# A change to a kernel

A Trainium2 kernel in Tile. Each change is traced through the code before it is run; then its result is given, and at the end why.

## The inputs

From the reference program:

~~~python
D_MODEL = 1024
BATCH = 1
SEQ = 1024
DEPTH = 2
GRID_W = 64
CTX_LEN = 256
W_CONV = D_MODEL
W_LRU = D_MODEL
W_EVEN = W_CONV + W_LRU
N_LRU_HEADS = 8
LRU_HEAD_DIM = W_LRU // N_LRU_HEADS
CONV_WIDTH = 31
CONV_PAD = (15, 15)
SHORT_CONV_WIDTH = 4
SHORT_CONV_PAD = (2, 1)
LRU_C = 8.0
W_POOL = 2 * D_MODEL
POOL_WINDOWS = (2, 4, 8, 16)
N_POOL_GROUPS = len(POOL_WINDOWS)
POOL_GROUP_DIM = W_POOL // N_POOL_GROUPS
N_EVEN = (DEPTH + 1) // 2
N_ODD = DEPTH // 2
RMS_EPS = 1e-6
LN_EPS = 1e-5
kernel_name = "hybrid_conv_rglru_pool_prefix_dit"
_drawn_inputs = setup_inputs
def setup_inputs(seed: int = 0) -> dict:
    key = jax.random.key(seed)
    ks = jax.random.split(key, 32)
    f32 = jnp.float32
    def nrm(k, shape, s):
        return s * jax.random.normal(k, shape, f32)
    ua = jax.random.uniform(ks[20], (N_EVEN, 2, W_LRU), f32, 0.9, 0.999)
    pa = ua ** (1.0 / LRU_C)
    lam = jnp.log(pa) - jnp.log1p(-pa)
    return {
        "x": nrm(ks[0], (BATCH, SEQ, D_MODEL), 1.0),
        "c": nrm(ks[1], (BATCH, D_MODEL), 1.0),
        "ctx": nrm(ks[2], (BATCH, CTX_LEN, D_MODEL), 1.0),
        "c_ctx": nrm(ks[3], (D_MODEL,), 1.0),
        "norm_g": 1.0 + nrm(ks[4], (DEPTH, D_MODEL), 0.1),
        "mod_w": nrm(ks[5], (DEPTH, D_MODEL, 3 * D_MODEL), 0.5 * D_MODEL ** -0.5),
        "mod_b": nrm(ks[6], (DEPTH, 3 * D_MODEL), 0.02),
        "ev_w_in": nrm(ks[7], (N_EVEN, D_MODEL, 3 * W_CONV + 2 * W_LRU), D_MODEL ** -0.5),
        "ev_conv_w": nrm(ks[8], (N_EVEN, CONV_WIDTH, W_CONV), CONV_WIDTH ** -0.5),
        "ev_conv_b": nrm(ks[9], (N_EVEN, W_CONV), 0.02),
        "ev_ln_g": 1.0 + nrm(ks[10], (N_EVEN, W_CONV), 0.1),
        "ev_ln_b": nrm(ks[11], (N_EVEN, W_CONV), 0.02),
        "ev_sconv_w": nrm(ks[12], (N_EVEN, SHORT_CONV_WIDTH, W_LRU), SHORT_CONV_WIDTH ** -0.5),
        "ev_sconv_b": nrm(ks[13], (N_EVEN, W_LRU), 0.02),
        "ev_w_r": nrm(ks[14], (N_EVEN, 2, N_LRU_HEADS, LRU_HEAD_DIM, LRU_HEAD_DIM), LRU_HEAD_DIM ** -0.5),
        "ev_b_r": nrm(ks[15], (N_EVEN, 2, W_LRU), 0.02),
        "ev_w_i": nrm(ks[16], (N_EVEN, 2, N_LRU_HEADS, LRU_HEAD_DIM, LRU_HEAD_DIM), LRU_HEAD_DIM ** -0.5),
        "ev_b_i": nrm(ks[17], (N_EVEN, 2, W_LRU), 0.02),
        "ev_lam": lam,
        "ev_w_out": nrm(ks[18], (N_EVEN, W_EVEN, D_MODEL), W_EVEN ** -0.5),
        "od_w_in": nrm(ks[21], (N_ODD, D_MODEL, 2 * W_POOL), D_MODEL ** -0.5),
        "od_w_grp": nrm(ks[22], (N_ODD, N_POOL_GROUPS, POOL_GROUP_DIM, POOL_GROUP_DIM), POOL_GROUP_DIM ** -0.5),
        "od_scale": 1.0 + nrm(ks[23], (N_ODD, W_POOL), 0.1),
        "od_w_out": nrm(ks[24], (N_ODD, W_POOL, D_MODEL), W_POOL ** -0.5),
        "final_g": 1.0 + nrm(ks[25], (D_MODEL,), 0.1),
    }
def setup_inputs(seed=0):
    import zlib
    import numpy as np
    out = dict(_drawn_inputs(seed))
    spreads = {}
    factors = {'ctx': 9.584,
     'ev_conv_b': 8.0,
     'ev_ln_g': 6.256,
     'ev_ln_b': 32.485,
     'ev_b_r': 51.438,
     'ev_b_i': 25.016,
     'od_scale': 3.492}
    for name, (base, spread) in spreads.items():
        noise = np.random.default_rng([zlib.crc32(name.encode()), seed]).standard_normal(out[name].shape)
        drawn = base * np.exp(spread * noise) if base else spread * noise
        out[name] = __import__('jax').numpy.asarray(drawn.astype(out[name].dtype))
    for name, factor in factors.items():
        out[name] = (out[name] * factor).astype(out[name].dtype)
    return out
~~~

## The kernel

This version passes the check below. Parts that the changes do not touch are left out, as marked.

~~~python
from contextlib import ExitStack, nullcontext
import numpy as np
import concourse.bass as bass
import concourse.tile as tile
from concourse import mybir
from concourse._compat import with_exitstack
F32 = mybir.dt.float32
F32R = mybir.dt.float32r
AF = mybir.ActivationFunctionType
ALU = mybir.AluOpType
PSUM = bass.MemoryType.PSUM
P = 128
S = 1024
C = 256
E = C + S
D = 1024
KT = D // P
H = 512
HALF = (slice(0, H), slice(H, S))
# ... lines 20 to 41 left out
def body(ctx, tc, xT, ctxT, cc, ccol, modT, modW, win, gw, wout, wu, grp, wg, wo1, small, edge, ident, outT):
    nc = tc.nc
    mult, add, sub = ALU.mult, ALU.add, ALU.subtract
    base = ctx.enter_context(tc.tile_pool(name="base", bufs=1))
# ... lines 46 to 52 left out
    dram = ctx.enter_context(tc.tile_pool(name="dram", bufs=1, space=bass.MemoryType.DRAM))
    wfold = [dram.tile([4, P, KT, P], F32, tag=f"wfold{g}", name=f"wfold{g}") for g in range(4)]
    yb_raw = [dram.tile([P, S], F32, tag=f"yb_raw{j}", name=f"yb_raw{j}") for j in range(KT)]
    y_raw = [{n: dram.tile([P, 2 * S], F32, tag=f"y_{n}_{p}", name=f"y_{n}_{p}") for n in BOPS} for p in range(2)]
    x1_part = [dram.tile([P, S], F32, tag=f"x1_part{j}", name=f"x1_part{j}") for j in range(KT)]
    def dtile(name, dt=F32):
        return dpool.tile([P, S], dt, tag="d", name=name)
    def xtile(name, dt=F32):
        return xpool.tile([P, S], dt, tag="x", name=name)
# ... lines 62 to 67 left out
    def wide(name):
        return pc.tile([P, S], F32, tag="xb", name=name)
# ... lines 70 to 189 left out
    m1 = base.tile([P, 1, 3 * KT], F32, name="m1")
# ... lines 191 to 236 left out
    with ExitStack() as sctx:
# ... lines 238 to 284 left out
        def fold_copy(n, s):
            if s == 0:
                outs[n] = fpool.tile([P, S], F32, tag="fo", name=f"fo_{n}").rearrange("p (m s c) -> p m s c", s=2, c=P)
# ... lines 288 to 601 left out
    us = []
# ... lines 603 to 618 left out
    def conv(j):
        acc_, late = banks(f"conv{j}", 0)
        ue, uo = us[j][:, 0::2], us[j][:, 1::2]
# ... lines 622 to 660 left out
    def ln_sums():
        for j in range(summed[0], ended[0]):
            for h in range(2):
                first = us[0][:, HALF[h]] if j == 1 else lnacc[h][:, :H]
                vec(nc.vector.tensor_tensor, out=lnacc[h][:, :H], in0=first, in1=us[j][:, HALF[h]], op=add)
        summed[0] = max(summed[0], ended[0])
    def edge_sum(j):
        vec(nc.vector.scalar_tensor_tensor, out=edge_junk, in0=us[j][:, 1::2][:, H - 8 :], scalar=-1.0,
            in1=taps[:, j, 0:16:2], op0=mult, op1=mult, accum_out=edges[:, j : j + 1])
    def spread_sum():
        j = spread_[0]
        edge_sum(j)
        vec(nc.vector.tensor_tensor, out=cL[:, HALF[j % 2]], in0=us[j][:, 1::2], in1=us[j][:, 0::2], op=add)
# ... lines 674 to 693 left out
    with ExitStack() as actx:
# ... lines 695 to 761 left out
        for j in range(KT):
# ... lines 763 to 819 left out
            us.append(u)
# ... lines 821 to 915 left out
    def d2tile(name, dt=F32):
        return d2pool.tile([P, S], dt, tag="d2", name=name)
# ... lines 918 to 1088 left out
    def ln_square(j, h):
        v = us[j][:, HALF[h]]
        vec(nc.vector.tensor_tensor, out=v, in0=v, in1=lnmu[h], op=sub)
        if j == 0:
            act(lnsq[h], v, AF.Square)
        else:
            lsq[j, h] = ttile(f"lsq{j}_{h}")
            act(lsq[j, h], v, AF.Square)
    def ln_add(j, h):
        if j > 0:
            vec(nc.vector.tensor_tensor, out=lnacc[h][:, :H] if j == KT - 1 else lnsq[h],
                in0=lnsq[h], in1=lsq.pop((j, h)), op=add)
    lnrt, lnr = {}, {}
    def ln_root(h, parts):
        ps, lnr[h] = banks(f"ms_ln{h}", h)
        mean(ps, parts)
        lnrt[h] = ttile(f"sq_ln{h}")
        act(lnrt[h], ps, AF.Sqrt, bias=eps_l)
    def ln_scale(h):
        vec(nc.vector.reciprocal, out=lnr[h], in_=lnrt[h])
        for j in range(KT):
            v = us[j][:, HALF[h]]
            vec(nc.vector.tensor_tensor, out=v, in0=v, in1=lnr[h], op=mult)
    def ln_silu(j, h):
        v = us[j][:, HALF[h]]
        act(v, v, AF.Silu, bias=col(O_L4 + j), scale=col(O_LNG + j))
    wob_ps = {}
    for m in range(KT):
        w = gws[KT + m]
        wob_ps[m] = [psum(f"wob{m}_{h}") for h in range(2)]
        steps = [mm3_fixed(wob_ps[m][h], w, (bh, bl), HALF[h]) for h in range(2)]
        if m == 0:
            for h in range(2):
                for _ in range(KT - 1):
                    next(steps[h])
        for h in range(2):
            all_of(steps[h])
            if (m, h) == (KT - 2, 0):
                while ended[0] < KT:
                    fill(1)
                ln_sums()
                for q, parts in enumerate([mean_parts(lnacc[q][:, :H], f"mu{q}") for q in range(2)]):
                    ln_mean(q, parts)
            elif m >= KT - 2:
                q = m - KT + 2
                for j in range(KT) if (m, h) != (KT - 1, 1) else ():
                    ln_square(j, q)
                    if j > 1:
                        ln_add(j - 2, q)
                if (m, h) != (KT - 1, 1):
                    for j in (KT - 2, KT - 1):
                        ln_add(j, q)
                    lnparts = mean_parts(lnacc[0][:, :H], "ln0") if q == 0 else lnparts
                else:
                    ln_root(0, lnparts)
                    lnparts = mean_parts(lnacc[1][:, :H], "ln1")
            wob_evict(m, h)
            fill(7)
            ln_sums()
        gb_weights(KT + m + 2)
    gaps = {}
    def ga_product(j, w, h):
        gaps[j, h] = psum(f"ga{j}_{h}")
        all_of(mm3_fixed(gaps[j, h], w, (hh, hl), HALF[h]))
    def ga_silu(j, h):
        act(gaps[j, h], gaps[j, h], AF.Silu)
    def ga_evict(j, h):
        v = us[j][:, HALF[h]]
        vec(nc.vector.tensor_tensor, out=v, in0=v, in1=gaps[j, h], op=mult)
    for n, j in enumerate((0, KH)):
        for h in range(2):
            ga_product(j, gws[2 * KT + n], h)
            if (n, h) == (0, 1):
                ln_root(1, lnparts)
    for h in range(2):
        ga_silu(0, h)
        ln_scale(h)
        for j in (0, KH, 1, KH + 1, 2, KH + 2, 3, KH + 3):
            ln_silu(j, h)
        ga_evict(0, h)
    for h in range(2):
# ... lines 1170 to 1175 stand in the diff
            for k in range(KT):
                for n in (k, KT + k):
                    raw = ttile(f"mod1_{n}_{q}")
                    nc.sync.dma_start(raw, modT[1, n, :, HALF[q]])
                    nc.vector.scalar_tensor_tensor(out=raw, in0=raw, scalar=1.0, in1=cH, op0=mult, op1=mult,
                                                   accum_out=m1p[:, n, q : q + 1])
                    if q:
                        nc.vector.scalar_tensor_tensor(out=m1[:, 0, n : n + 1], in0=m1p[:, n, 0:1],
                                                       scalar=m1p[:, n, 1:2], in1=col(O_MB + 3 * KT + n),
                                                       op0=add, op1=add)
                if q:
                    mod_scale(m1, a1, 1, k)
                yield
    mods = mod_halves()
    ring_n = 0
    def ring_w(name):
        nonlocal ring_n
        tag = ("wh", "wl", "d", "d")[ring_n % 4]
        ring_n += 1
        return dtile(name, F32R) if tag == "d" else wpool.tile([P, D], F32R, tag=tag, name=name)
    def wo_weights(m):
        return wquad([wout[m + i, 0] for i in range(2)], f"woa{m}", ring_w, mid=last_split if m == 2 else None)
    wo_ops = {}
    wo_steps = wquad_steps(wo_ops, [wout[i, 0] for i in range(2)], "woa0", ring_w)
    ya = {}
    for name in BOPS[:4]:
        operand(ya, name, d2tile, "ya")
    kept = {name: [] for name in BOPS[4:]}
    for i in range(KH):
        (b11, b12), (b21, b22) = [[us[j][:, h] for h in HALF] for j in (i, KH + i)]
        t1, t2, t3, t4 = b11, ttile(f"yat2_{i}"), b12, b21
        for j in (i, KH + i):
            if i:
                w = wload(win[2 * KT + j], f"ga{j}", nc.gpsimd)
            if j == KT - 1:
                next(wo_steps)
            for h in range(2):
                if i:
                    ps = psum(f"ga{j}_{h}")
                    mm3(ps, w, (hh, hl), HALF[h])
                    nc.scalar.activation(ps, ps, AF.Silu)
                    v = us[j][:, HALF[h]]
                    nc.vector.tensor_tensor(out=v, in0=v, in1=ps, op=mult)
                if h == 0:
                    split_op(ya, "b11" if j == i else "b21", i, us[j][:, HALF[0]])
            if j == i:
                nc.vector.tensor_tensor(out=t1, in0=b12, in1=b11, op=sub)
                split_op(ya, "t1", i, t1)
        nc.vector.tensor_tensor(out=t2, in0=b22, in1=t1, op=sub)
        t2_low = split_op(ya, "t2", i, t2)[1]
        nc.vector.tensor_tensor(out=t3, in0=b22, in1=b12, op=sub)
        nc.vector.tensor_tensor(out=t4, in0=b21, in1=t2, op=sub)
        for name, v in zip(BOPS[4:], (t3, b22, t4)):
            kept[name].append(v)
        for _ in range((4, 6, 0, 0)[i]):
            next(mods)
    all_of(wo_steps)
    w0 = tuple(wo_ops[n] for n in range(1, 8))
    def split_kept(name):
        for i in range(KH):
            split_op(ya, name, i, kept[name][i])
    for name in BOPS[4:]:
        operand(ya, name, dtile, "ya")
        if name != "t4":
            with tc.issue_after(t2_low.ins):
                split_kept(name)
    def last_split():
        with tc.issue_after(parted[1].ins):
            split_kept("t4")
    x1 = [None] * KT
    squared, added = [None], [None]
    nacc = [atile("n1acc0"), atile("n1acc1")]
    def square_acc(acc_, v, first, name):
        if first:
            nc.scalar.activation(acc_, v, AF.Square)
        else:
            q = ttile(name)[:, : v.shape[-1]]
            squared[0] = nc.scalar.activation(q, v, AF.Square)
            added[0] = nc.vector.tensor_tensor(out=acc_, in0=acc_, in1=q, op=add)
    copied_, kept_out = [None], []
# ... lines 1256 to 1278 left out
            put(1, 1, c, 0)
            if kept_out:
                stores(kept_[0], len(kept_out))
        if pend is not None:
            pend()
        linked(b, p6, ops["t2"], False, False)
        with tc.high_priority(offset=EVAC):
            put(0, 1, b, 0)
        linked(a, p2, ops["b21"], False, True)
        with tc.issue_after(evac.ins):
            nxt_ = ahead()
        with tc.high_priority(offset=EVAC):
            put(0, 0, a, None)
        def run(name):
            n, p, ps = dict(t3=(1, p7, b), b22=(0, p3, c))[name]
            linked(ps, p, ops[name], False, name == "b22")
            with tc.high_priority(offset=EVAC):
                put(n, 1, ps, 1)
        for name in order:
            run(name)
        def last():
            linked(b, p4, ops["t4"], False, True)
            with tc.high_priority(offset=EVAC):
                put(1, 0, b, None)
        return nxt_, (last if len(order) == 2 else (lambda: run("t3"), last))
    def woa(m, w, ahead, pend):
        for q in range(2):
            x1[m + q] = xtile(f"x1_{m + q}")
        def put(i, h, x, part):
            v, dr = x1[m + i][:, HALF[h]], x1_part[m + i][:, HALF[h]]
            if part != 1:
                nc.sync.dma_start(v, dr)
            nc.vector.scalar_tensor_tensor(out=v, in0=x, scalar=m0[:, 0, 2 * KT + m + i : 2 * KT + m + i + 1],
                                           in1=v, op0=mult, op1=add)
            if part != 0:
                if m < KT - 4 or (m == KT - 4 and (i, h) == (0, 0)):
                    nc.sync.dma_start(dr, v)
                else:
                    late.append((dr, v))
                    if wlate:
                        late_stores()
                square_acc(nacc[h][:, :H], v, (m, i) == (0, 0), f"n1q{m}_{i}_{h}")
        return quad_linked(w, f"woa{m}", ya, put, ahead, {0: ("b22",), KT - 2: ("t3", "b22")}.get(m, ("b22", "t3")),
                           pend, m % 4 == 2)
    late, wlate, g2, w2 = [], [], [], []
    def late_stores():
        while late:
            with tc.issue_after(wlate[0].ins):
                nc.sync.dma_start(*late.pop(0))
    W2 = [None, None, dtile, dtile]
    def w_raw(g, kp, out, eng=nc.gpsimd, low=None):
        raw = wpool.tile([P, D], F32, tag="wr", name=f"wr_wu_{g}_{kp}")
        d = nc.sync.dma_start(raw, wu[g, kp])
        if out is None:
            hi, lo = [wpool.tile([P, D], F32R, tag=v, name=f"{v}_wu_{g}_{kp}") for v in ("wh", "wl")]
        else:
            hi, lo = [out(f"{v}_wu_{g}_{kp}", F32R) for v in ("wh", "wl")]
        split_held(raw, hi, lo, eng, low)
        return d, (hi, lo)
    def woa_ahead(m):
        w = wo_weights(m + 2) if m < KT - 2 else None
        for _ in range((0, 4, 2, 0)[m // 2]):
            next(mods)
        if m == KT - 4:
            sel2.append(hpool.tile([P, H], F32R, tag="cH", name="sel2"))
            selector(sel2[0], nc.gpsimd)
        if m == KT - 2:
            with ExitStack() as octx:
                for v in parted:
                    octx.enter_context(tc.issue_after(v.ins))
                g2.append(fold_in(2, d2tile, d2tile))
                octx.enter_context(tc.issue_after(graws[2].ins))
                for kp in range(2):
                    d, w_ = w_raw(2, kp, W2[kp], nc.vector)
                    w2.append(w_)
            wlate.append(d)
            late_stores()
        return w
    sel2 = []
    last_ = None
# ... lines 1359 to 1364 stand in the diff
    with tc.issue_after(squared[0].ins):
        nc.scalar.activation(hpool.tile([P, 1], F32, name="spare"), eps_r, AF.Sqrt)
    def mmo(*args, **kw):
        return on("pe", nc.tensor.matmul, *args, **kw)
    def fold_run(g, kp, gs, w):
        for ps, a, b, start, stop in fold_steps(g, kp, gs, w, vtile):
            mmo(ps, a, b, start=start, stop=stop)
    for kp in range(2, 4):
        w2.append(w_raw(2, kp, W2[kp], (nc.vector, nc.gpsimd)[kp - 2], added[0])[1])
    fold_run(2, 0, g2[0], w2[0])
    ms_n = wide("ms_n")[:, : 2 * P]
    with tc.high_priority(offset=EVAC):
        row_sums(ms_n, nacc, mmo)
        root = ttile("rt_n")[:, : 2 * P]
        rooted = nc.scalar.activation(root, ms_n, AF.Sqrt, bias=eps_r)
        nc.vector.reciprocal(root, root)
        nparts = tpool.tile([P, 2, 2 * P], F32R, tag="t", name="hl_n")
        nc.vector.tensor_copy(out=nparts[:, 0], in_=root)
        halved = nc.vector.tensor_tensor(out=nparts[:, 1], in0=root, in1=nparts[:, 0].bitcast(F32), op=sub)
    g3 = fold_in(3, d2tile, wr_tile, rooted, halved)
    w3 = [w_raw(3, kp, dtile, low=halved)[1] for kp in range(2)]
    fold_run(2, 1, g2[0], w2[1])
    rs = banks("rs", 0)
    with tc.high_priority(offset=EVAC):
        row_spread(rs, sel2[0], nparts, mmo)
    idD = hpool.tile([P, H], F32, tag="cH", name="idD")[:, :P]
    nc.sync.dma_start(idD, ident)
    for kp in range(2, 4):
        fold_run(2, kp, g2[0], w2[kp])
    for kp in range(2):
        fold_run(3, kp, g3, w3[kp])
    def ring_x(name):
        return xpool.tile([P, S], F32R, tag="x", name=name)
    first_ring = iter(["wh", "wl", "wh", "wl"])
    def ring_first(name):
        tag = next(first_ring, None)
        return dtile(name, F32R) if tag is None else wpool.tile([P, D], F32R, tag=tag, name=name)
    def v_weights(m, ring, **kw):
        return wquad([wfold[(m + i) // 4][(m + i) % 4].rearrange("p k c -> p (k c)") for i in range(2)], f"v{m}", ring, **kw)
    bx = {}
    def split_x(name, i, src, shift, eng):
        hi, lo = bx[name]
        if shift is None:
            split(src, hi[i], lo[i], eng)
        else:
            high = nc.scalar.activation(hi[i], src, AF.Identity, bias=shift)
            nc.vector.scalar_tensor_tensor(out=lo[i], in0=src, scalar=shift, in1=hi[i].bitcast(F32), op0=add, op1=sub)
            return high
    def scaled(h, k):
        v = x1[k][:, HALF[h]]
        nc.vector.scalar_tensor_tensor(out=v, in0=v, scalar=a1[:, 0, k : k + 1], in1=rs[h], op0=mult, op1=mult)
        return v
    def shift(k):
        return m1[:, 0, k : k + 1]
    for name in ("b11", "b21"):
        operand(bx, name, dtile, "x")
    for name in ("t2", "t1", "t3", "b22"):
        operand(bx, name, d2tile, "x")
    operand(bx, "t4", dtile, "x")
    for i in range(KH):
        highs = split_x("b11", i, scaled(0, i), shift(i), None)
    with tc.issue_after(highs.ins):
        for kp in range(2, 4):
            w3.append(w_raw(3, kp, dtile)[1])
    for kp in range(2, 4):
        fold_run(3, kp, g3, w3[kp])
    xt = [(atile if i < 2 else ttile)(f"xt3_{i}")[:, :H] for i in range(KH)]
    xs = [block_sums(x1[i][:, HALF[0]], scaled(1, i), scaled(0, KH + i), scaled(1, KH + i), xt[i], nc.vector, False)
          for i in range(KH)]
    wv0 = v_weights(0, ring_first, hold=subbed[0])
    for i in range(KH):
        split_x("t1", i, xs[i]["t1"], None, nc.vector)
    def split_row(name):
        for i in range(KH):
            split_x(name, i, xs[i][name], dsh[:, i : i + 1] if name == "t3" else shift(KH + i), None)
    for name, ahead in (("t2", -3), ("b21", -2)):
        with tc.issue_after(folded[ahead].ins):
            split_row(name)
    def last_operands():
        for name in ("t3", "b22"):
# ... lines 1445 to 1500 left out
    def y_operand(ops, part, name, raw_tile, alloc, later=None, hold=None):
        hi, lo = [], []
        for q in range(2):
# ... lines 1504 to 1508 left out
            d = nc.sync.dma_start(r, y_raw[part][name][:, q * S : (q + 1) * S])
# ... lines 1510 to 1526 left out
    def wo_ring(tags):
        def ring(name):
# ... lines 1529 to 1531 left out
            if tag == "x":
                return xpool.tile([P, S], F32R, tag="x", name=name)
# ... lines 1534 to 1540 left out
    for m in range(0, NK, 2):
# ... lines 1542 to 1582 left out
        elif m <= KT:
            n = 2 * KT + m - 2
            for q in range(2):
                raw = dtile(f"mod1_{n + q}")
                nc.sync.dma_start(raw, modT[1, n + q])
                mod_tile(m1, 1, n + q, raw, (cL2,), raw)
# ... lines 1589 to 1620 left out
    def gated(k, v, x):
        return nc.vector.scalar_tensor_tensor(out=v, in0=x, scalar=m1[:, 0, 2 * KT + k : 2 * KT + k + 1],
# ... lines 1623 to 1674 left out
    def x2_load(m):
        with tc.issue_after(loaded[0].ins):
            for k in (m, m + 1):
                x1[k] = (xtile if k < KH else dtile)(f"x2_{k}")
                nc.sync.dma_start(x1[k], x1_part[k])
    x2_load(0)
    def wo1_put(m):
        def put(i, h, x, part):
            v = x1[m + i][:, HALF[h]]
# ... lines 1684 to 1751 left out
    def square(k, cols, alloc=ttile):
        q = alloc(f"fq{k}_{cols.start}")[:, : cols.stop - cols.start]
        t("act", nc.scalar.activation, q, x1[k][:, cols], AF.Square) if alloc is not ttile else \
            nc.scalar.activation(q, x1[k][:, cols], AF.Square)
# ... lines 1756 to 1760 left out
    def last_half0(m, w, ahead=None, pend=None):
        p1, p2, p3, p4, p5, p6, p7 = w
        a, d, b = psum(f"qa_l{m}"), psum(f"qd_l{m}"), psum(f"qb_l{m}")
        (x0, x1_), (y0, y1) = [[x1[m + i][:, h] for h in HALF] for i in range(2)]
# ... lines 1765 to 1806 left out
    part = (slice(H, H + H // 2), slice(H + H // 2, S))
# ... lines 1808 to 1817 left out
    def gate(k, cols, x):
        t("dve", gated, k, x1[k][:, cols], x)
# ... lines 1820 to 1843 left out
    def out(cols, by_pool, by_vec, v, rr):
# ... lines 1845 to 1849 left out
        for k in by_pool:
            t("pool", nc.gpsimd.tensor_tensor, out=piece(k), in0=x1[k][:, cols], in1=rr, op=mult)
        def vec():
            k = by_vec.pop(0)
            t("dve", nc.vector.scalar_tensor_tensor, out=piece(k), in0=x1[k][:, cols],
# ... lines 1855 to 1866 left out
    t("dve", gated, m + 1, x1[m + 1][:, HALF[1]], s5)
# ... lines 1868 to 1925 left out
def layout(i):
# ... lines 1927 to 1973 left out
    return {
        "xT": f(x.T.reshape(KT, P, S)),
# ... lines 1976 to 1991 left out
def kernel(**inputs):
# ... lines 1993 to 1998 left out
    args.append(nc.dram_tensor("outT", (KT, P, S), F32, kind="ExternalOutput").ap())
# ... lines 2000 to 2003 left out
    return np.ascontiguousarray(out.reshape(D, S).T).reshape(1, S, D)
~~~

## The check

Each version is built for the chip and then run in the instruction-level simulator with its race detector on. The run must end, and the outputs must be finite and agree with the reference within bounds. A version can fail by a data race, a semaphore race, a deadlock, NaN or inf, wrong values, a read of memory that it has not written, or a refusal by the build. The simulator fills memory that was never written with NaN and refuses most reads of bytes that still belong to an earlier tile. Tile gives a tile its slot at its first write; tiles of one tag take their slots in the order in which the code first writes them, while other ready work may be reordered; a deadlock over slots is found when the kernel is built. The race detector takes semaphore waits and drains, with what follows from them, as order. Queue order serves between TensorE's matmuls and transposes, except in the row-tile case below; on another engine it does not order a compute instruction's write after an earlier compute instruction's read, whatever the distance. It also counts as data races, when nothing orders them, two engines on one PSUM bank and 32-partition quadrant, reads included; two matmuls from different row tiles of one tiling mode into one bank and quadrant; and two Pool instructions in which different Q7 cores both read or both write the same 16 partitions, the cores being counted from each operand's start partition. A wait on an engine's compute instruction covers its earlier compute instructions. Most reads of SBUF or PSUM bytes last written under another tensor's name are refused, padding included.

## Change 1, to the kernel above

~~~diff
--- before.py
+++ after.py
@@ -1170,6 +1170,9 @@
         ga_silu(KH, h)
         ga_evict(KH, h)
     fixed[0] = False
+    for n in range(8):
+        dbg = dram.tile([P, S], F32, tag=f"dbgu{n}", name=f"dbgu{n}")
+        nc.sync.dma_start(dbg, us[n])
     def mod_halves():
         for q in range(2):
             load_c(0, cH, HALF[q])
@@ -1359,6 +1362,14 @@
     for m in range(0, KT, 2):
         w0, last_ = woa(m, w0, lambda: woa_ahead(m), last_)
     last_()
+    for n in range(8):
+        dbg = dram.tile([P, S], F32, tag=f"dbgx{n}", name=f"dbgx{n}")
+        nc.sync.dma_start(dbg, x1[n])
+    for n in range(2):
+        dbg = dram.tile([P, H], F32, tag=f"dbgn{n}", name=f"dbgn{n}")
+        nc.sync.dma_start(dbg, nacc[n][:, :H])
+    dbg = dram.tile([P, 3*KT], F32, tag=f"dbgm0", name=f"dbgm0")
+    nc.sync.dma_start(dbg, m1[:, 0, :])
     dsh = hpool.tile([P, KH], F32, name="dsh")
     nc.vector.tensor_tensor(out=dsh, in0=m1[:, 0, KH:KT], in1=m1[:, 0, 0:KH], op=sub)
     last["pe"], linked_[0] = linked_[0], None
~~~

### Trace

1. The diff in order.
   - Hunk 1, after `fixed[0] = False`: eight DRAM tiles `dbgu0` to `dbgu7`, [128, 1024] F32, each filled by a sync DMA from `us[n]`.
   - Hunk 2a, after `last_()`: eight DRAM tiles `dbgx{n}`, filled from `x1[n]`.
   - Hunk 2b: `dbgn0` and `dbgn1`, [128, 512], from `nacc[n][:, :H]`.
   - Hunk 2c: `dbgm0`, [128, 24], from `m1[:, 0, :]`. No SBUF or PSUM tile is added, and semaphores are left to Tile.

2. Names and slots. The pool `dram` has bufs=1 and every new tag is distinct. The new bytes are 8 × 512 KiB, 8 × 512 KiB, 2 × 256 KiB and 12 KiB, about 8.5 MiB of HBM, which the Trainium skill puts at 24 GiB per core pair. Space closes.

3. Legality. Each transfer is SBUF to DRAM, F32 to F32, issued from sync with neither cast nor transpose. Partitions come from dim 0. `m1` is `[P, 1, 3 * KT]`, so `m1[:, 0, :]` is [128, 24], equal to `[P, 3*KT]`. Shapes agree.

4. Are all 1024 columns of `us[n]` written at hunk 1? For n=0, `ln_square`, `ln_scale`, `ln_silu` and `ga_evict` rewrite both halves in place. For n=3, `ln_scale` and `ln_silu` cover both halves, and for n=7 the same. Later code writes `us` again: `v = us[j][:, HALF[h]]` with `in0=v, in1=ps`, and `t1 = b11` with `out=t1`. Does such a write overtake the dump? Tile tracks the DMA's read and puts a wait on the later write, so the order is a semaphore and not queue position. This read closes.

5. Is `x1[n]` whole after `last_()`? `woa` runs for m = 0, 2, 4, 6 and sets `x1[m + q]` with `xtile`. `put` writes v at (i, h) for both i and both h. The last trip leaves `linked(b, p4, ops["t4"], ...)` and `put(1, 0, b, None)` to `last`, which `last_()` runs. The tiles are still held, since `scaled` reads `x1[k]` later. `nacc[h][:, :H]` is first written by `AF.Square` at (m, i) == (0, 0) for each h, then accumulated. Both are whole.

6. Can a dump stall the sync queue into a cycle? The x1 dumps wait for the last `put`, whose weights and `x1_part` loads were written earlier in the code. Loads after the dumps, such as `w_raw(2, kp, ...)` for kp = 2 and 3, feed only later instructions. No printed instruction that a dump waits on depends on a DMA behind it.

7. Which columns of `m1` are written before hunk 2c? The printed writer is `out=m1[:, 0, n : n + 1]` under `for n in (k, KT + k)` with q = 1. At k=0 that is columns 0 and 8; at k=4, 4 and 12; at k=7, 7 and 15. The generator yields 2 × 8 = 16 times. It is advanced 4 + 6 + 0 + 0 = 10 in the KH loop and 0 + 4 + 2 + 0 = 6 in `woa_ahead`, 16 in all, so columns 0 to 15 are complete.

8. Who writes columns 16 to 23? The later loop has `elif m <= KT:` with `n = 2 * KT + m - 2` and `mod_tile(m1, 1, n + q, raw, ...)`. At m=2 that gives 16 and 17; at m=4, 18 and 19; at m=8, 22 and 23. All are written in the code after the dump, and `gated` reads `2 * KT + k` only after that. The original code reads earlier only `m1[:, 0, KH:KT]`, `m1[:, 0, 0:KH]` and `shift(k)`, within 0 to 7.

9. Could Tile hold the dump until those columns arrive? It orders a read after earlier writes in the code; a later write waits for the read instead. Lines 191 to 236 are left out, and no initialisation of `m1` is printed. The bytes sit in pool `base`, bufs=1, under a tag of their own. The dump therefore reads 8 × 4 = 32 bytes per partition that nothing has written, on every schedule.

10. Weighing. Steps 2 to 6 give no fault. Step 9 is certain on what is printed: the `dbgm0` DMA takes eight unwritten columns, which the simulator holds as NaN. The output path itself is unchanged, so wrong values are not expected. The forecast is a refusal for reading memory never written; the same bytes seen as NaN on the way is the nearest alternative.

Verdict before the run: it reads memory that it has not written, or goes out of bounds (chance of passing: 7 in 100).

### Result

The version read memory that it had not written, or went out of bounds.

~~~text
RuntimeError: Attempt to read data for sbuf tensor m1_134 (id: 20) accessed memory that's partially uninitialized
~~~

## Trying a fix

Step 9 found it: `m1_134` is the tile `m1`, and "partially uninitialized" fits columns 0 to 15 written and 16 to 23 not. A repair must confine `dbgm0` to the `2 * KT` finished columns; the other dumps read whole tiles.

~~~diff
--- before.py
+++ after.py
@@ -1369,6 +1369,6 @@
         dbg = dram.tile([P, H], F32, tag=f"dbgn{n}", name=f"dbgn{n}")
         nc.sync.dma_start(dbg, nacc[n][:, :H])
-    dbg = dram.tile([P, 3*KT], F32, tag=f"dbgm0", name=f"dbgm0")
-    nc.sync.dma_start(dbg, m1[:, 0, :])
+    dbg = dram.tile([P, 2 * KT], F32, tag=f"dbgm0", name=f"dbgm0")
+    nc.sync.dma_start(dbg, m1[:, 0, : 2 * KT])
     dsh = hpool.tile([P, KH], F32, name="dsh")
     nc.vector.tensor_tensor(out=dsh, in0=m1[:, 0, KH:KT], in1=m1[:, 0, 0:KH], op=sub)
~~~

The 16 advances of `mods` write columns 0 to 15 before the dump, and both sides of the DMA are now [128, 16]. No SBUF or PSUM space is added. The remaining risk is a fault that the first one hid, such as one from the `us`, `x1` or `nacc` dumps or from the changed order of sync DMAs; the printed code shows none, so a pass is likely. Chance of passing: 88 in 100.

The patched version passed the check.

The run confirms that the narrowed read cures the fault; it was not run on a chip. The dump gives up columns 16 to 23. "A repair must confine `dbgm0`" is too strong: a dump after the last `mod_tile` into `m1` would keep all 24 columns. "The other dumps read whole tiles" is not shown for `nacc[n][:, :H]`: it is written as a slice, and the width of its tile is not printed. The columns that it takes are written.

## Why change 1 failed

The deciding rule is the checker's refusal to read unwritten memory. Before the change the printed reads were protected by place: `gated` takes its late columns only after the loop that fills them.

On a chip the DMA would copy 32 stale bytes per partition into `dbgm0`, which no printed line reads, so the result should not suffer (not run).

The trace in hindsight. The forecast was right, by the true cause: steps 7 to 9, with step 8's list of the late writers deciding it.

Step 8's "reads earlier only `m1[:, 0, KH:KT]`, `m1[:, 0, 0:KH]` and `shift(k)`" is more than the print supports: `mod_scale(m1, a1, 1, k)` is also handed `m1`, and its body is left out. Nothing turns on it.

Step 9 rested on left-out lines for the lack of an earlier fill of `m1`; the message settles that. The patched version keeps the `us`, `x1` and `nacc` dumps, so the doubts of steps 4 to 6 are closed in the simulator.

To carry over. When a read of a tile, such as a debug dump, is added partway through a kernel, list which columns each writer fills and whether it stands before the read in the code; a tile filled in stages may be read only over the columns already written.
